# A change to a kernel

A Trainium2 kernel in raw Bass. Each change is traced through the code before it is run; then its result is given, and at the end why.

## The inputs

From the reference program:

~~~python
D_MODEL = 1024
BATCH = 1
SEQ = 512
DEPTH = 1
GRID_W = 64
CTX_LEN = 256
CHUNK = 128
RET_HEADS = 4
RET_DK = 128
RET_DV = 128
ML_HEADS = 4
ML_DH = 128
RET_W = RET_HEADS * RET_DK
RET_VW = RET_HEADS * RET_DV
ML_W = ML_HEADS * ML_DH
N_ML_GATES = 4 * ML_HEADS
FFN_HIDDEN = -((-8 * D_MODEL) // (3 * 256)) * 256
ROPE_BASE = 10000.0
EPS = 1e-6
IN_WIDTHS = (RET_W, RET_W, RET_VW, RET_VW, ML_W, ML_W, ML_W, ML_W, N_ML_GATES, D_MODEL, D_MODEL)
IN_COLS = sum(IN_WIDTHS)
DEPTH_2 = 4
N_MIXERS = 3
N_A = (DEPTH_2 + 2) // 3
N_B = (DEPTH_2 + 1) // 3
N_C = DEPTH_2 // 3
NORM_EPS = 1e-6
Q_BLOCK = 128
NEG_INF = -1e30
MOD_GAIN = 0.5
A_HEADS = 8
A_Q_RANK = 512
A_KV_RANK = 256
A_NOPE = 128
A_ROPE = 64
A_VDIM = 128
A_WIDTH = A_HEADS * A_VDIM
A_IN = A_Q_RANK + A_KV_RANK + A_ROPE + A_WIDTH
B_HEADS = 16
B_KV_HEADS = 4
B_GROUP = B_HEADS // B_KV_HEADS
B_HDIM = 64
B_WINDOW = 128
B_BLOCK = 128
B_WIDTH = B_HEADS * B_HDIM
B_KVW = B_KV_HEADS * B_HDIM
C_WIDTH = D_MODEL
def setup_inputs(seed=0):
    out = dict(first_inputs(seed))
    for name, value in second_inputs(seed + 1).items():
        if name != "x":
            out[name + "_2"] = value
    return out
def setup_inputs(seed=0):
    import zlib
    import numpy as np
    out = dict(_drawn_inputs(seed))
    spreads = {}
    factors = {'norm1_gain': 5.105,
     'norm2_gain': 8.0,
     'g_pre_2': 7.23,
     'g_post_2': 8.0,
     'a_g_q_2': 8.0,
     'a_g_kv_2': 8.0,
     'b_sink_2': 8.0,
     'c_conv_b_2': 5.258,
     'c_f_freq_2': 8.0}
    for name, (base, spread) in spreads.items():
        noise = np.random.default_rng([zlib.crc32(name.encode()), seed]).standard_normal(out[name].shape)
        drawn = base * np.exp(spread * noise) if base else spread * noise
        out[name] = __import__('jax').numpy.asarray(drawn.astype(out[name].dtype))
    for name, factor in factors.items():
        out[name] = (out[name] * factor).astype(out[name].dtype)
    return out
~~~

## The kernel

This version passes the check below. Parts that the changes do not touch are left out, as marked.

~~~python
import math
from collections import deque
from contextlib import ExitStack
import numpy as np
import concourse.bass as bass
from concourse import mybir
F32 = mybir.dt.float32
F32R = mybir.dt.float32r
ALU = mybir.AluOpType
ACT = mybir.ActivationFunctionType
AX = mybir.AxisListType
P = 128
# ... lines 13 to 33 left out
    def up(self, *names, by=1):
        if not self.counted:
            self.n += by
            for x in names:
                self.at[x] = self.n
                if isinstance(x, Place):
                    x.by = self
        return self.sem, by
    def of(self, name):
        return self.sem, self.at[name] if self.counted else self.at.get(name, 0)
# ... lines 44 to 49 left out
    def take(self):
        return Place(*self.free.popleft())
# ... lines 52 to 55 left out
    def drop(self, *places):
        for x in places:
            self.free.append((x.i, x))
class Gate:
    def __init__(self, engine):
        self.engine, self.top = engine, {}
    def wait_ge(self, sem, n):
        if n > self.top.get(sem.name, 0):
            self.top[sem.name] = n
            if self.engine is not None:
                self.engine.wait_ge(sem, n)
# ... lines 67 to 76 left out
def build_program(nc, I, O):
# ... lines 78 to 85 left out
    act = Signal(sem("act_stage_done"))
# ... lines 87 to 110 left out
    onesr = sb([P, P], F32R, name="onesr")
    zeror = sb([P, P], F32R, name="zeror")
    ident = sb([P, P], name="ident")
# ... lines 114 to 116 left out
    TMP = sb([P, NT, T], name="tmp")
# ... lines 118 to 120 left out
    ps = ctx.enter_context(nc.psum_tensor("ps", [P, 8, 512], F32))
# ... lines 122 to 125 left out
    s0 = ExitStack()
# ... lines 127 to 193 left out
    H2 = {1: [sb([P, NX], name="h2", stack=sC) for _ in range(2)], 0: [sb([P, NC_], name="h2c", stack=sC) for _ in range(2)]}
    W3 = [sb([P, 512], name="w3", stack=sC) for _ in range(2)]
    KF0 = sb([P, 4, 2, 2, 256], name="kf", stack=sC)
# ... lines 197 to 212 left out
    def col(name, i=0, n=1, p0=0, p1=P):
        a, _ = CAT[name]
        return cols[p0:p1, a + i:a + i + n]
# ... lines 216 to 223 left out
    banks, tmps = Ring(8), Ring(NT)
    mring, smr = Ring(NM), Ring(4)
    def stage(kind, *args):
        order.append((kind, args))
# ... lines 228 to 333 left out
    def wide_stages(n, nk, rhs, src, groups, evac, off=0, warm=()):
        gs = [Tile(nk, rhs, src, groups, off) for _ in range(n)]
        gs[0].warm = warm
# ... lines 337 to 381 left out
        bk = [banks.take() for _ in cs]
# ... lines 383 to 515 left out
        rs, bk, at = {}, {}, {}
# ... lines 517 to 584 left out
        bk = [banks.take() for _ in range(2)]
# ... lines 586 to 790 left out
    for half in range(2):
# ... lines 792 to 821 left out
        bk = [[banks.take()] for _ in range(2)]
# ... lines 823 to 828 left out
        sx, sc, both = normed(0)
# ... lines 830 to 898 left out
        bk, R = [banks.take()], tmps.take()
# ... lines 900 to 1130 left out
        bank = g.banks[i]
# ... lines 1132 to 1384 left out
    TAB = {1: HHf[:, 0:4096], 0: HHf[:, 4096:5120]}
# ... lines 1386 to 1399 left out
    def hyena(l, before, att_free):
        plain.update(i for i, x in enumerate(tiles) if isinstance(x, tuple) and x[0] in ("long", "short"))
        wt["limit"] = max(plain)
        def network(a, b, free):
# ... lines 1404 to 1408 left out
            stage("sine", a, 1, bk, n, i, j)
# ... lines 1410 to 1416 left out
            stage("sine", a, 2, bk, n, i, j)
            banks.drop(bk)
            tmps.drop(i)
            stage("net_split", a, n, j, free)
            tmps.drop(j)
            yield
        def conv(c):
            def evac(g):
                t = tmps.take()
                stage("conv3", c, g, t)
# ... lines 1427 to 1451 left out
        def spectra(m, following):
# ... lines 1453 to 1464 left out
            for half in range(2):
                for k in range(nt):
                    bk, t = banks.take(), tmps.take()
                    stage("filter", m, half, k, nt, bk, t, p, free)
# ... lines 1469 to 1475 left out
                for b in range(nt // 2):
# ... lines 1477 to 1482 left out
                    stage("kf", m, half, b, nt, seg, bk, kf_, kf_at[m], t, free)
# ... lines 1484 to 1486 left out
            spec[m] = (dve, ("kf", m, 1, nt // 2 - 1))
# ... lines 1488 to 1496 left out
        def convolve(m):
# ... lines 1498 to 1501 left out
            s0 = held[m, 0]
            for o in range(2):
                sl = [tmps.take() for _ in range(1 + seg)]
                stage("fold", m, o, n, s0, sl)
                yield
                for k in range(nt // 2):
                    bk = banks.take()
                    stage("z_turn", m, o, k, n, bk, sl, seg)
# ... lines 1510 to 1512 left out
                ib = [banks.take() for _ in range(1 + seg)]
                for f in range(nt):
                    bk = banks.take()
                    stage("forward", m, o, f, seg, bk)
                    if f:
                        stage("inverse", m, o, f - 1, seg, ib)
                    i, j = tmps.take(), tmps.take()
                    stage("spectrum", m, o, f, seg, bk, i, j, kf_, spec[m], kf_at[m] if o == 1 and f == nt - 1 else None)
                    banks.drop(bk)
                    tmps.drop(i, j)
                    yield
# ... lines 1524 to 1530 stand in the diff
                    kfr[seg].drop(kf_at[m])
                    stage("z_out", l, m, a, n, q, s0)
                    ups[seg].drop(s0)
                load_u(seg)
            yield
        def gate(c):
            def evac(g):
                box["g"] = g
                silu_evac(l, c)(g)
# ... lines 1540 to 1566 left out
        stage("tables_fill", 1)
        stage("tables_fill", 0)
# ... lines 1569 to 1594 left out
    before = mla(0, 0, enter_0, True, start_free)
    before = swa(1, before, tail(0))
    before = hyena(2, before, tail(1))
# ... lines 1598 to 1601 left out
    before = mla(3, 1, enter_3, False, tail(2))
# ... lines 1603 to 1607 left out
    def wait_all(w, *marks):
        for m in marks:
            if m is None:
                continue
            if isinstance(m, Place):
                w.wait_ge(*emptied(m))
            elif isinstance(m, tuple) and isinstance(m[0], Signal):
                w.wait_ge(*m[0].of(m[1]))
            else:
                wait_all(w, *m)
    def fold_at(n, sl, c):
        return TMP[:, sl[c].i, 0:n] if n == NX else TMP[:, sl[0].i, n * c:n * c + n]
    def inv_at(n, ib, c):
        return ps[:, ib[c].i, 0:n] if n == NX else ps[:, ib[0].i, n * c:n * c + n]
    def tensor_program(e, w):
# ... lines 1623 to 1626 left out
        def warm(place, *paced):
            w.wait_ge(*act.of("zeror"))
            w.wait_ge(*emptied(place))
            for mark, n in paced:
                wait_all(w, mark)
                for _ in range(n):
                    e.matmul(ps[:, place.i, :], zeror[:, :], onesr[:, 0:1].broadcast_to([P, 512]), start=True, stop=True)
# ... lines 1634 to 1653 left out
        def gain_sum(bk, j, t):
# ... lines 1655 to 1659 left out
            e.matmul(ps[:, bk.i, 0:NX], COEF[:, 15:16].broadcast_to([P, P]), TMP[:, t.i, NC_:T], start=False, stop=True).then_inc(*pe.up("gain_sum", j))
# ... lines 1661 to 1721 left out
        def ml_cols(bk):
            w.wait_ge(*dve.of("ml_a"))
            w.wait_ge(*pool.of("ident"))
            for tt in range(6):
# ... lines 1726 to 1728 left out
                x = e.transpose(ps[:, p.i, (tt % 4) * P:(tt % 4) * P + P], GT[:, tt * P:tt * P + P], ident[:, :])
                if tt in (3, 5):
                    x.then_inc(*pe.up(("ml_cols", tt // 4)))
        def row(r):
            return ident[:, r:r + 1].broadcast_to([P, P])
# ... lines 1734 to 1754 left out
        def ml_floors(b):
            w.wait_ge(*act.of("ml_floor"))
            w.wait_ge(*emptied(b))
            for j in range(4):
                x = e.transpose(ps[:, b.i, j * P:j * P + P], BC[:, NC_ + j * P:NC_ + j * P + P], ident[:, :])
# ... lines 1760 to 1823 left out
        def turn(u, c, n, b, p):
            w.wait_ge(*emptied(b))
            last = 2 * c + n == len(u["keys"])
            for s in range(2):
                w.wait_ge(*dve.of(("prob", u["l"], u["h"], u["qt"], s)))
                for q in range(n):
                    o = (2 * q + s) * P
                    x = e.transpose(ps[:, b.i, o:o + P], TMP[:, u["t"][s].i, (2 * c + q) * P:(2 * c + q + 1) * P], ident[:, :])
# ... lines 1832 to 1848 left out
            w.wait_ge(*s_fw.of("fw"))
            w.wait_ge(*emptied(bk))
            e.matmul(ps[0:64, bk.i, 0:n], FW[0:33, 0, :], TMP[0:33, z.i, 0:n], start=True, stop=True).then_inc(*pe.up(("net", a, 1), z))
        def net_2(a, n, j, bk):
            w.wait_ge(*act.of(("sine", a, 1)))
            w.wait_ge(*emptied(bk))
            e.matmul(ps[0:64, bk.i, 0:n], FW[:, 1, :], TMP[0:64, j.i, 0:n], start=True, stop=True).then_inc(*pe.up(("net", a, 2), j))
        def filter_(m, half, k, nt, bk, t, p, free):
            seg = 1 - m // 4
# ... lines 1858 to 1864 stand in the diff
            kr_ = kr_of(m)
            for k in range(nt):
                par, k2 = k // (nt // 2), k % (nt // 2)
                L = weights_at(g, k)
                if k2 == 0:
                    w.wait_ge(*emptied(bk[par]))
                x = e.matmul(ps[:, bk[par].i, :], L, kr_[:, 512 * k:512 * k + 512], start=k2 == 0, stop=k2 == nt // 2 - 1)
                if k < nt - 1:
                    done(x, g, k, False)
            x.then_inc(*pe.up(("tab", m, half, b), *[("w", i) for i in ends.get((g, nt - 1), [])]))
        def z_turn(m, o, k, n, bk, sl, seg):
# ... lines 1876 to 1879 left out
            for g in range(2):
                for c in range(2):
                    t = fold_at(n, sl, c)[:, h * g + k * P:h * g + k * P + P]
                    x = e.transpose(ps[:, bk.i, (2 * g + c) * P:(2 * g + c + 1) * P], t, ident[:, :])
# ... lines 1884 to 1897 left out
        def inverse(m, o, f, seg, ib):
# ... lines 1899 to 1901 left out
            w.wait_ge(*s_tab[2 * seg + 1].of(("inv", seg)))
            y = YR[seg][f % 2]
            for c in range(2):
                if f == 0:
                    wait_all(w, ib)
                for g in range(2):
                    first = g == 0 and (seg == 1 or c == 0)
                    last = g == 1 and (seg == 1 or c == 1)
                    x = e.matmul(inv_at(n, ib, c)[:, h * g:h * g + h], y[:, 256 * g + P * c:256 * g + P * c + P], table("inv", seg, g, f, 0, h),
                                 start=f == 0 and first, stop=f == nt - 1 and last)
            x.then_inc(*pe.up(("inv", m, o, f)))
        do = {"shift": shift, "zeros": zeros, "sum_squares": sum_squares, "gain_sum": gain_sum, "plain_sum": plain_sum, "product": product, "tokens": tokens, "r_score": r_score, "r_value": r_value,
              "head_sum": head_sum, "ml_cols": ml_cols, "ml_max": ml_max, "m_score": m_score, "m_value": m_value, "ml_floors": ml_floors, "m_den": m_den, "m_row": m_row,
              "out_sum": out_sum, "score": score, "turn": turn, "value": value, "net_in": net_in, "net_2": net_2, "filter": filter_,
              "tab": tab, "z_turn": z_turn, "forward": forward, "inverse": inverse}
# ... lines 1917 to 1919 left out
    def scalar_program(e, w):
        A = e.activation
        def begin():
# ... lines 1923 to 1929 left out
            A(onesr[:, :], ones[:, :], ACT.Copy)
            A(zeror[:, :], ones[:, :], ACT.Copy, scale=0.0).then_inc(*act.up("zeror"))
# ... lines 1932 to 1957 left out
        def weights(m):
# ... lines 1959 to 1964 left out
            A(WSLOT[i][0], raw[:, m % NR, :], ACT.Copy).then_inc(*whi.up(m))
        def coef1():
            w.wait_ge(*s_cols.of("cols"))
            A(LGT, col("decay", 0, 8), ACT.Abs).then_inc(*act.up("lg0"))
# ... lines 1969 to 1975 left out
        def split(g, b, src, hi, lo, scale, name, place, extra=None):
            wait_all(w, (pe, g), place, extra)
            A(hi, src, ACT.Copy, scale=1.0 if scale is None else scale).then_inc(*act.up(name))
        def rope(g, b, src, cs, cs_mark, scale, swap, j, m, name):
            wait_all(w, (pe, g), m)
            A(TMP[:, m.i, 0:src.shape[1]], src, ACT.Copy).then_inc(*act.up(("rope", name), b))
        def rope_split(m, n, hi, lo, name, free):
            wait_all(w, (dve, ("roped", name)), free)
            A(hi, TMP[:, m.i, 0:n], ACT.Copy).then_inc(*act.up(name))
        def evict(g, b, src, dst, scale, name, place):
            wait_all(w, (pe, g), place)
            A(dst, src, ACT.Copy, scale=scale).then_inc(*act.up(name, b))
        def rope_plain(g, b, src, scale, j, m, dst, name, place):
            wait_all(w, (pe, g), j)
            for d, s, c in SW64:
                x = A(TMP[d:d + c, j.i, 0:NX], src[s:s + c, :], ACT.Copy, scale=scale)
# ... lines 1992 to 2002 left out
        def r_out(h, o):
            wait_all(w, (pe, ("r_value", h, 5)), h0)
            A(F[:, h, 0:NX], ps[:, o.i, :], ACT.Copy).then_inc(*act.up(("r_out", h), o))
# ... lines 2006 to 2018 left out
        def gates(g, bk, t):
            wait_all(w, (pe, g), t)
            for i, (a, b) in enumerate(SEGS):
                A(TMP[:, t.i, a:b], ps[:, bk[i].i, 0:b - a], ACT.Identity, bias=col("gate_b")).then_inc(*act.up(("gates", i), bk[i]))
# ... lines 2023 to 2034 left out
        def ml_max(h, d, b):
# ... lines 2036 to 2042 left out
            A(MBB[:, h % 2, d, :], ps[:, b.i, :], ACT.Copy).then_inc(*act.up(("mb", h, d), b))
# ... lines 2044 to 2060 left out
        def m_row(h, d, b, m):
            w.wait_ge(*pe.of(("m_row", h, d)))
            A(TMP[:, m.i, 0:NX], ps[:, b.i, :], ACT.Copy).then_inc(*act.up(("m_row", h, d), b))
# ... lines 2064 to 2066 left out
        def y_split(h):
# ... lines 2068 to 2070 left out
            A(YP[0][:, h, :], F[:, h, 0:NX], ACT.Copy).then_inc(*act.up(("y", h)))
# ... lines 2072 to 2076 left out
        def merge_split(c, g):
            wait_all(w, (dve, ("merge", c)), (pe, g))
            A(HH[:, c, 0:NX], F[:, c, 0:NX], ACT.Copy, scale=0.5).then_inc(*act.up(("Hm", c)))
# ... lines 2080 to 2082 left out
        def ffn_split(half, jj, t):
# ... lines 2084 to 2086 left out
            A(HB[0][:, jj, :], TMP[:, t.i, 0:NX], ACT.Copy).then_inc(*act.up(("hid", half, jj)))
        def setup2(t):
            w.wait_ge(*pool.of("ident"))
            A(identr[:, :], ident[:, :], ACT.Copy).then_inc(*act.up("identr"))
            w.wait_ge(*s_ptmp[t.i].of("amask"))
            A(MSK2[:, :], TMP[:, t.i, 0:384], ACT.Copy).then_inc(*act.up("setup2", t))
        def cq(l, c, g, free):
            wait_all(w, (pe, g), free)
            for i, ((a, b), p) in enumerate(zip(g.groups, g.banks)):
                A(CQ[:, c, a:b], ps[:, p.i, 0:b - a], ACT.Copy).then_inc(*act.up(("cq", l, c, a), p))
        def rope_raw(g, b, src, m, r, dst, name):
            wait_all(w, (pe, g), r)
            for d, s, c in SW32:
                x = A(TMP[d:d + c, r.i, 0:NX], src[s:s + c, :], ACT.Copy)
            x.then_inc(*act.up(("rot", name)))
        def raw_copy(g, b, src, dst, name):
            wait_all(w, (pe, g), cq_free[name[1]])
            A(dst, src, ACT.Copy).then_inc(*act.up(name, b))
# ... lines 2105 to 2109 left out
        def half(l, k, a, hlast):
            wait_all(w, hlast, (act, ("krc", l)) if k == 6 else None, (dve, ("kr", l) if k == 6 else ("latent", l, k)))
            A(HH[:, k, a:T], CQ[:, k, a:T], ACT.Copy).then_inc(*act.up(("half", l, k)))
# ... lines 2113 to 2122 left out
        def turn(u, c, n, b, p):
            wait_all(w, (pe, ("turn", u["l"], u["h"], u["qt"], c)), p, u["ptfree"])
            A(PT[:, p.i, 0:256 * n], ps[:, b.i, 0:256 * n], ACT.Copy).then_inc(*act.up(("pt", u["l"], u["h"], u["qt"], c), b))
        def stack(g, src, dst, name, free):
            wait_all(w, (pe, g) if g else (dve, ("roped", name)), free)
            for s in range(2):
                x = A(dst[0:64, s, :], src[64 * s:64 * s + 64, :], ACT.Copy)
            x.then_inc(*act.up(name))
        def v_twice(l, g, b, i, free):
            wait_all(w, (pe, g), free)
            for d in range(2):
                out = V4[:, 2 * i:2 * i + 2, :].rearrange("p a (h d c) -> p (a h) d c", h=4, d=2)[:, :, d, :]
                x = A(out, ps[:, b.i, :].rearrange("p (a c) -> p a c", c=64), ACT.Copy)
            x.then_inc(*act.up(("v2", l, 0, i), b))
        def o_split(l, k, a, b, src, att_end):
            wait_all(w, src, att_end)
            A(HH[:, k, a:b], F[:, k, a:b], ACT.Copy).then_inc(*act.up(("o", l, k)))
        def out_take(l, k, a, b, g, j, att_end):
            wait_all(w, (pe, g), (dve, ("o", l, k)))
            for (c0, c1), p in zip(g.groups, g.banks):
                A(F[:, k, c0:c1], ps[:, p.i, 0:c1 - c0], ACT.Copy).then_inc(*act.up(("oc", l, k, c0), p))
# ... lines 2144 to 2147 left out
        def sine(a, n_, bk, n, i, j):
            w.wait_ge(*dve.of(("sine", a, n_)))
            A(TMP[0:64, j.i, 0:n], TMP[0:64, i.i, 0:n], ACT.Sin).then_inc(*act.up(("sine", a, n_), i))
        def net_split(a, n, j, free):
            wait_all(w, (act, ("sine", a, 2)), free)
            for half in range(2):
                for r in range(2):
                    for odd in range(2):
                        x = A(H2[int(a > 0)][half][64 * r:64 * r + 64, odd * (n // 2):(odd + 1) * (n // 2)], TMP[0:64, j.i, odd:n:2],
                              ACT.Copy, scale=1.0 - 2.0 * half * (1 - r))
            x.then_inc(*act.up(("net", a), j))
        def conv3(c, g, t):
            cw, _ = CAT["conv_w"]
            wait_all(w, (pe, g), t)
            for (a, b), p in zip(g.groups, g.banks):
                A(TMP[:, t.i, a:b], ps[:, p.i, 0:b - a], ACT.Identity, scale=cols[:, cw + 24 + c:cw + 25 + c],
                  bias=col("conv_b", c)).then_inc(*act.up(("cv", c, a)))
        def filter_(m, half_, k, nt, bk, t, p, free):
            wait_all(w, (s_del[p.i], m), (s_tc, "tc"), t)
            A(TMP[:, t.i, 0:256], DEL[p.i][:, :], ACT.Exp, scale=TC[:, (2 if m < 4 else 0) + k:(3 if m < 4 else 1) + k]).then_inc(*act.up(("dec", m, half_, k)))
        def kf(m, half_, b, nt, seg, bk, kf_, place, t, free):
            wait_all(w, (pe, ("tab", m, half_, b)), t)
            out, src = TMP[:, t.i, 0:512], ps[:, bk[0].i, :]
            if half_ == 0:
                x = A(out, src, ACT.Copy, scale=0.5 / SEG[seg][1])
            else:
                x = A(out, src, ACT.Identity, scale=col("sig", 1 - seg))
            x.then_inc(*act.up(("ke", m, half_, b)))
        def tables_fill(seg):
# ... lines 2177 to 2179 left out
            for name, nk, nb in (("fwd", h // P, 1), ("inv", 1, h // P)):
                w.wait_ge(*s_tab[2 * seg + (name == "inv")].of((name, seg)))
                for g in range(2):
                    for k in range(nk if name == "fwd" else nb):
                        for odd in range(2):
                            if name == "fwd":
                                dst, src = table(name, seg, g, k, h, n), table(name, seg, 1 - g, k, 0, h)
                            else:
                                dst, src = table(name, seg, g, k + nb, 0, h), table(name, seg, 1 - g, k, 0, h)
# ... lines 2189 to 2194 stand in the diff
        do = {"begin": begin, "square": square, "rstd": rstd, "norm_a": norm_a, "weights": weights, "coef1": coef1, "cond2s": cond2s,
              "split": split, "rope": rope, "rope_split": rope_split, "evict": evict, "rope_plain": rope_plain, "decay": decay, "r_out": r_out,
              "head_sq": head_sq, "head_rstd": head_rstd, "ret_gate": ret_gate, "gates": gates, "ml_logf": ml_logf, "ml_cols": ml_cols, "ml_max": ml_max,
# ... lines 2198 to 2204 stand in the diff
    def vector_program(e, w):
        TT, TS, STT = e.tensor_tensor, e.tensor_scalar, e.scalar_tensor_tensor
        def modulate(buf, c, both, junk_free, last):
            if junk_free:
                w.wait_ge(*dve.of(junk_free))
            x = e.tensor_tensor_reduce(junk[:, :], buf, cb[:, 0, :], 1.0, 0.0, ALU.mult, ALU.add, MODX[:, c:c + 1])
            if not both:
                return x.then_inc(*dve.up(("junk", c), *last))
            x.then_inc(*dve.up(("junk", c)))
            w.wait_ge(*dve.of(("junk", c)))
            return e.tensor_tensor_reduce(buf, buf, cb[:, 1, :], 1.0, 0.0, ALU.mult, ALU.add, MODC[:, c:c + 1]).then_inc(*dve.up(("modc", c), *last))
        def begin():
            w.wait_ge(*act.of("cc"))
            STT(CC[:, 16:32], CC[:, 16:32], 1.0, CC[:, 0:16], ALU.add, ALU.mult).then_inc(*dve.up("cc0"))
            w.wait_ge(*dve.of("cc0"))
            TS(CC[:, 16:32], CC[:, 16:32], 0.5, None, ALU.mult).then_inc(*dve.up("cc"))
            for n in range(4):
# ... lines 2222 to 2224 left out
                STT(t, t, 1.0, c, ALU.add, ALU.mult).then_inc(*dve.up(("cb0", n)))
# ... lines 2226 to 2244 left out
        def cond2s(n, t):
# ... lines 2246 to 2248 left out
            STT(x, x, 1.0, c, ALU.add, ALU.mult).then_inc(*dve.up(("cb2s", n)))
            w.wait_ge(*dve.of(("cb2s", n)))
            TS(c, x, 0.5, None, ALU.mult).then_inc(*dve.up(("cb2", n), t))
        def coef1():
            w.wait_ge(*s_cols.of("cols"))
            w.wait_ge(*pe.of(("shift", 7)))
            pb = ps[:, b_shift.i, 0:16].rearrange("p (k c) -> p k c", c=2)
            TT(MODX[:, 0:8], pb[:, :, 0], cols[:, ba:ba + 8], ALU.add)
            TT(MODC[:, 0:8], pb[:, :, 1], cols[:, ba:ba + 8], ALU.add).then_inc(*dve.up("sh1", b_shift))
# ... lines 2258 to 2261 left out
            STT(COEF[:, 0:8], MODX[:, 8:16], 1.0, col("g1", 0, 8), ALU.add, ALU.mult)
            STT(COEF[:, 8:16], MODC[:, 8:16], 1.0, col("g1", 0, 8), ALU.add, ALU.mult).then_inc(*dve.up("coef1"))
            w.wait_ge(*dve.of("coef1"))
            w.wait_ge(*act.of("lg2"))
            STT(LG, col("decay", 0, 8), 0.0, LGT, ALU.min, ALU.subtract).then_inc(*dve.up("lg"))
        def norm_a(gen, k, src, segs, A_, B_, coef, off, R, rname, hfree, t):
            wait_all(w, src, coef, rname, t)
            for s, (a, b) in enumerate(segs):
                x = STT(TMP[:, t.i, a:b], F[:, k, a:b], A_[s][:, k:k + 1], TMP[:, R.i, a:b], ALU.mult, ALU.mult)
                x.then_inc(*dve.up(("na", gen, k, s)))
        def norm_b(gen, k, segs, B_, off, t, *last):
            for s, (a, b) in enumerate(segs):
                w.wait_ge(*act.of(("hh", gen, k, s)))
                w.wait_ge(*dve.of(("na", gen, k, s)))
                x = STT(HL[:, k, a - off:b - off], TMP[:, t.i, a:b], B_[s][:, k:k + 1], HH[:, k, a - off:b - off].bitcast(F32), ALU.add, ALU.subtract)
                if s == len(segs) - 1:
                    x.then_inc(*dve.up(("H", gen, k), t, *last))
        def weights_lo(m):
# ... lines 2280 to 2283 left out
            TT(lo, raw[:, m % NR, :], hi.bitcast(F32), ALU.subtract).then_inc(*wlo.up(m))
        def split(g, b, src, hi, lo, scale, name, place, extra=None):
            w.wait_ge(*act.of(name))
            if scale is None:
                x = TT(lo, src, hi.bitcast(F32), ALU.subtract)
            else:
                x = STT(lo, src, scale, hi.bitcast(F32), ALU.mult, ALU.subtract)
# ... lines 2291 to 2299 left out
        def rope_split_lo(m, n, hi, lo, name):
            w.wait_ge(*act.of(name))
            TT(lo, TMP[:, m.i, 0:n], hi.bitcast(F32), ALU.subtract).then_inc(*dve.up(name, m))
        def rope_plain(g, b, src, scale, j, m, dst, name, place):
            rot, tm = TMP[:, j.i, 0:NX], TMP[:, m.i, 0:NX]
            wait_all(w, (act, ("rot", name)), (s_cs, "cs"), m)
            STT(tm, src, scale, CS[:, 0, :], ALU.mult, ALU.mult).then_inc(*dve.up(("rope0", name), b))
# ... lines 2307 to 2335 left out
        def head_scale(f, scale, i):
            w.wait_ge(*act.of(("rstd", ("hn", f))))
            STT(F[:, f, 0:NX], F[:, f, 0:NX], scale, TMP[:, i.i, 0:NX], ALU.mult, ALU.mult).then_inc(*dve.up(("hn", f), i))
        def ret_gate(c, g, b, t):
            tm = TMP[:, t.i, 0:NX]
            w.wait_ge(*act.of(("rg", c)))
            STT(tm, tm, 1.0, ps[:, b.i, :], ALU.add, ALU.mult).then_inc(*dve.up(("rg", c), b))
            w.wait_ge(*dve.of(("rg", c)))
            w.wait_ge(*dve.of(("hn", c)))
            STT(F[:, c, 0:NX], tm, 0.5, F[:, c, 0:NX], ALU.mult, ALU.mult).then_inc(*dve.up(("ret_y", c), t))
        def ml_logf(rt, i, lf):
            wait_all(w, (act, "lf2"), lf)
            STT(TMP[:, lf.i, :], TMP[:, rt.i, :], 0.0, TMP[:, i.i, :], ALU.min, ALU.subtract).then_inc(*dve.up("lf", i))
        def scan(out, x, init, o):
            return e.tensor_tensor_scan(out, x, x, init, o, ALU.bypass)
        def both(dst, src, s0, o, name, *more):
            q = 64 + s0
            scan(dst[64:68, 0:NC_][:, ::-1], src[q:q + 4, 0:NC_][:, ::-1], 0.0, o).then_inc(*dve.up(name + "0"))
            scan(dst[0:4, :], src[s0:s0 + 4, :], 0.0, o)
            w.wait_ge(*dve.of(name + "0"))
            scan(dst[64:68, NC_:T][:, ::-1], src[q:q + 4, NC_:T][:, ::-1], dst[64:68, 0:1], o).then_inc(*dve.up(name, *more))
        def ml_scan(rt, lf):
# ... lines 2358 to 2365 left out
            TT(GT[:, :], RAW, BC[:, :], ALU.subtract).then_inc(*dve.up("ml_a", rt))
# ... lines 2367 to 2378 left out
        def m_score(h, t, d, kb, qb, b, m, span):
# ... lines 2380 to 2384 left out
            TS(TMP[:, m.i, dg:dg + P], MBB[:, h % 2, d, dg:dg + P], ac, 0.0, ALU.subtract, ALU.max).then_inc(*dve.up(("md", h, t, d)))
# ... lines 2386 to 2414 left out
        def m_inv(h, b, m):
# ... lines 2416 to 2420 left out
            STT(c, ps[:, b.i, 0:8], -1.0, FCOL[:, h, :, :].rearrange("p d j -> p (d j)"), ALU.mult, ALU.max).then_inc(*dve.up(("m0", h)))
# ... lines 2422 to 2443 left out
        def ml_gate(c, g, b, t):
            w.wait_ge(*act.of(("mo", c)))
            w.wait_ge(*dve.of(("ml_o", c)))
            STT(F[:, 4 + c, 0:NX], TMP[:, t.i, 0:NX], 1.0, F[:, 4 + c, 0:NX], ALU.add, ALU.mult).then_inc(*dve.up(("ml_gate", c), t))
        def y_split(h):
            w.wait_ge(*act.of(("y", h)))
            TT(YP[1][:, h, :], F[:, h, 0:NX], YP[0][:, h, :].bitcast(F32), ALU.subtract).then_inc(*dve.up(("y", h)))
        def merge(c, u, t):
            for i in range(2):
# ... lines 2453 to 2455 left out
                STT(tm, tm, 1.0, ps[:, u[i].banks[0].i, :], ALU.add, ALU.mult).then_inc(*dve.up(("mg", c, i), u[i].banks[0]))
# ... lines 2457 to 2461 left out
        def merge_split(c, g):
            w.wait_ge(*act.of(("Hm", c)))
            w.wait_ge(*dve.of(("merge", c)))
            STT(HL[:, c, 0:NX], F[:, c, 0:NX], 0.5, HH[:, c, 0:NX].bitcast(F32), ALU.mult, ALU.subtract).then_inc(*dve.up(("Hm", c)))
        def residual1(c, g, b, t):
            wait_all(w, (pe, g), (s_ptmp[t.i], ("x0", c)), (dve, ("modsum", "g1")), (dve, ("Hm", c)))
            STT(F[:, c, NC_:T], ps[:, b.i, :], MODX[:, 16 + c:17 + c], TMP[:, t.i, 0:NX], ALU.mult, ALU.add).then_inc(*dve.up(("x1", c), b, t))
        def coef2():
            w.wait_ge(*dve.of(("modsum", "g2")))
            STT(COEF[:, 0:8], MODX[:, 32:40], 1.0, col("g2", 0, 8), ALU.add, ALU.mult).then_inc(*dve.up("coef2"))
        def ffn_gate(half, jj, u, t):
# ... lines 2473 to 2475 left out
            STT(tm, tm, 1.0, ps[:, bg.i, :], ALU.add, ALU.mult).then_inc(*dve.up(("fg", half, jj), bg))
            w.wait_ge(*dve.of(("fg", half, jj)))
            w.wait_ge(*pe.of(u[1]))
            STT(tm, tm, 0.5, ps[:, bu.i, :], ALU.mult, ALU.mult).then_inc(*dve.up(("fu", half, jj), bu))
        def ffn_split(half, jj, t):
            w.wait_ge(*act.of(("hid", half, jj)))
            TT(HB[1][:, jj, :], TMP[:, t.i, 0:NX], HB[0][:, jj, :].bitcast(F32), ALU.subtract).then_inc(*dve.up(("hid", half, jj), t))
        def ffn_out(half, c, g, b):
            wait_all(w, (pe, g), (dve, ("ffn", 0, c) if half else ("x1", c)), (dve, ("H", 1, 7)))
            STT(F[:, c, NC_:T], ps[:, b.i, :], MODX[:, 40 + c:41 + c], F[:, c, NC_:T], ALU.mult, ALU.add).then_inc(*dve.up(("ffn", half, c), b))
        def final_gain(k, R, last):
# ... lines 2487 to 2489 left out
            STT(F[:, k, NC_:T], F[:, k, NC_:T], col("gf", k), TMP[:, R.i, NC_:T], ALU.mult, ALU.mult).then_inc(*dve.up(("xf", k), *last))
        def coef_gain():
            gf, x = col("gf", 0, 8), COEF[:, 8:16]
# ... lines 2493 to 2497 left out
        def square_add(c, sums, t):
# ... lines 2499 to 2506 left out
            else:
                for i in range(2):
                    w.wait_ge(*dve.of(("sqa", i, c - 1)))
                STT(a, x, g, a, ALU.mult, ALU.add).then_inc(*dve.up(("sqa", 0, c)))
                TT(b, b, x, ALU.add).then_inc(*dve.up(("sqa", 1, c), t))
        def setup2(t):
            TS(NSINK[:, :], col("sink", 0, 16), -1.0, None, ALU.mult).then_inc(*dve.up("nsink"))
        def coef_in(l):
            c0, c = 48 + 24 * l, 32 + 32 * l
            w.wait_ge(*dve.of(("modsum", f"sc{l}")))
            STT(COEF[:, c:c + 8], MODX[:, c0 + 8:c0 + 16], 1.0, col("g_pre", 8 * l, 8), ALU.add, ALU.mult)
            STT(COEF[:, c + 8:c + 16], MODC[:, c0 + 8:c0 + 16], 1.0, col("g_pre", 8 * l, 8), ALU.add, ALU.mult).then_inc(*dve.up(("coef_in", l)))
        def coef_out(l):
            c0, c = 48 + 24 * l, 48 + 32 * l
            w.wait_ge(*dve.of(("modsum", f"ga{l}")))
            TT(COEF[:, c:c + 8], MODX[:, c0 + 16:c0 + 24], col("g_post", 8 * l, 8), ALU.mult)
            TT(COEF[:, c + 8:c + 16], MODC[:, c0 + 16:c0 + 24], col("g_post", 8 * l, 8), ALU.mult).then_inc(*dve.up(("coef_out", l)))
        def o_split(l, k, a, b, src, att_end):
            w.wait_ge(*act.of(("o", l, k)))
            wait_all(w, src)
            TT(HL[:, k, a:b], F[:, k, a:b], HH[:, k, a:b].bitcast(F32), ALU.subtract).then_inc(*dve.up(("o", l, k)))
# ... lines 2528 to 2531 left out
        def out_add(l, k, a, b, R, last):
# ... lines 2533 to 2535 left out
            STT(F[:, k, a:b], F[:, k, a:b], COEF[:, c + k:c + k + 1], TMP[:, R.i, a:b], ALU.mult, ALU.mult).then_inc(
# ... lines 2537 to 2548 left out
        def latent(l, k, a, b, gain, R, rid, segs, last):
# ... lines 2550 to 2552 left out
            STT(CQ[:, k, a:b], CQ[:, k, a:b], gain, TMP[:, R.i, a:b], ALU.mult, ALU.mult).then_inc(*dve.up(("latent", l, k), *last))
# ... lines 2554 to 2562 left out
        def half(l, k, a, hlast):
            w.wait_ge(*act.of(("half", l, k)))
            TT(HL[:, k, a:T], CQ[:, k, a:T], HH[:, k, a:T].bitcast(F32), ALU.subtract).then_inc(*dve.up(("half", l, k)))
# ... lines 2566 to 2570 left out
        def bias(u, s, sm):
# ... lines 2572 to 2576 left out
            else:
                sink = NSINK[:, 2 * h:2 * h + 2]
                w.wait_ge(*dve.of("nsink"))
                STT(S_[:, 2 + s:3 + s], S_[:, s:s + 1], -u["scale"], sink[:, s:s + 1], ALU.mult, ALU.min).then_inc(*dve.up(("mx", l, h, qt, s)))
                if s:
                    w.wait_ge(*dve.of(("mx", l, h, qt, 1)))
                    TT(S_[:, 6:8], S_[:, 2:4], sink, ALU.subtract).then_inc(*dve.up(("sk", l, h, qt)))
# ... lines 2584 to 2596 left out
        def stack_lo(src, dst, name, b):
            w.wait_ge(*act.of(name))
            for s in range(2):
                x = TT(dst[64:128, s, :], src[64 * s:64 * s + 64, :], dst[0:64, s, :].bitcast(F32), ALU.subtract)
            x.then_inc(*dve.up(name, b))
        def take(u):
            l, h, q0, n = u["l"], u["h"], u["q0"], u["n"]
            a, p = q0 * P, u["box"]["b"]
            w.wait_ge(*pe.of(("value", l, h, u["qt"], (len(u["keys"]) - 1) // 2)))
            for x, _ in u["segs"]:
                w.wait_ge(*dve.of(("silu", l, h, x)))
            if u["kind"] == "swa":
                for hh in range(2):
                    f = F[64 * hh:64 * hh + 64, h, a:a + n * P].rearrange("p (q c) -> p q c", c=P)
                    o = ps[64 * hh:64 * hh + 64, p.i, 0:256 * n].rearrange("p (q h c) -> p q h c", h=2, c=P)[:, :, hh, :]
                    x = TT(f, f, o, ALU.mult)
            else:
                x = TT(F[:, h, a:a + 256 * n], F[:, h, a:a + 256 * n], ps[:, p.i, 0:256 * n], ALU.mult)
            x.then_inc(*dve.up(("take", l, h, q0), p))
        def sine(a, n_, bk, n, i, j):
            y, k = TMP[0:64, i.i, 0:n], TMP[0:64, j.i, 0:n]
            wait_all(w, (pe, ("net", a, n_)), i, j)
            TS(y, ps[0:64, bk.i, 0:n], col("f_b1" if n_ == 1 else "f_b2", p1=64), col("f_freq", p1=64), ALU.add, ALU.mult).then_inc(*dve.up(("s0", a, n_), bk))
            w.wait_ge(*dve.of(("s0", a, n_)))
# ... lines 2621 to 2623 left out
            for q, c in enumerate((6.28125, 0.0019350051879882812, 3.0199159819e-07)):
                w.wait_ge(*dve.of((f"s{2 + q}", a, n_)))
                STT(y, k, -c, y, ALU.mult, ALU.add).then_inc(*dve.up((f"s{3 + q}", a, n_)))
            w.wait_ge(*dve.of(("s5", a, n_)))
            TS(y, y, 3.1415925, -3.1415925, ALU.min, ALU.max).then_inc(*dve.up(("sine", a, n_)))
        def conv3(c, g, t):
            cw, _ = CAT["conv_w"]
            for (a, b), p in zip(g.groups, g.banks):
                n, tm, pb = b - a, TMP[:, t.i, a:b], ps[:, p.i, :]
                w.wait_ge(*act.of(("cv", c, a)))
                STT(tm[:, 1:n], pb[:, 0:n - 1], cols[:, cw + c:cw + c + 1], tm[:, 1:n], ALU.mult, ALU.add).then_inc(*dve.up(("cw", c, a)))
                w.wait_ge(*dve.of(("cw", c, a)))
                x = STT(tm[:, 0:n - 1], pb[:, 1:n], cols[:, cw + 48 + c:cw + 49 + c], tm[:, 0:n - 1], ALU.mult, ALU.add)
                x.then_inc(*dve.up(("conv3", c, g.groups[0][0]), p))
        def filter_(m, half_, k, nt, bk, t, p, free):
            w.wait_ge(*act.of(("dec", m, half_, k)))
            w.wait_ge(*pe.of(("filter", m, half_, k)))
            wait_all(w, free)
            dec = TMP[:, t.i, 0:256].rearrange("p (o c) -> p o c", o=1).broadcast_to([P, 2, 256])
            x = TT(kr_of(m)[:, 512 * k:512 * k + 512].rearrange("p (o c) -> p o c", o=2), ps[:, bk.i, :].rearrange("p (o c) -> p o c", o=2), dec, ALU.mult)
            x.then_inc(*dve.up(("filt", m, half_, k), bk, t))
        def kf(m, half_, b, nt, seg, bk, kf_, place, t, free):
# ... lines 2646 to 2649 left out
            odd = ps[:, bk[1].i, :].rearrange("p (o c) -> p o c", o=2)
            for i, sign in enumerate((1.0, -1.0)):
                c = (SG[:, 3 - seg:4 - seg] if i else col("sig", 1 - seg)) if half_ else sign * 0.5 / SEG[seg][1]
                x = STT(kf_[:, b + i * (nt // 2), :, half_, :], odd, c, even, ALU.mult, ALU.add)
            x.then_inc(*dve.up(("kf", m, half_, b), *bk, t))
        def fw_in(free):
            wait_all(w, free)
            for i in range(2):
                TS(SG[:, i:i + 1], col("sig"), (1 - 2 * i) * 2.0 * NX, None, ALU.mult)
            TS(SG[:, 2:4], col("sig", 0, 2), -1.0, None, ALU.mult).then_inc(*dve.up("signs"))
        def fold(m, o, n, s, sl):
# ... lines 2661 to 2663 left out
            for g in range(2):
                x = TT(fold_at(n, sl, 0)[:, h * g:h * g + h], u[:, 0:h], u[:, h:n][:, ::-1], (ALU.add, ALU.subtract)[g])
            x.then_inc(*dve.up(("fold", m, o)))
        def spectrum(m, o, f, seg, bk, i, j, kf_, tkf, done):
            k2 = kf_[:, f, o, :, :]
            pb = ps[:, bk.i, :].rearrange("p (a b) -> p a b", a=2)
            m1, m2, y = TMP[:, i.i, 0:512], TMP[:, j.i, 0:512], YR[seg][f % 2]
            wait_all(w, (pe, ("fwd", m, o, f)), tkf, i, j)
            TT(m2.rearrange("p (a b) -> p a b", a=2), pb[:, ::-1, :], k2, ALU.mult).then_inc(*dve.up(("sp2", m, o, f)))
            TT(m1.rearrange("p (a b) -> p a b", a=2), pb, k2, ALU.mult).then_inc(*dve.up(("sp1", m, o, f), bk, *([done] if done else [])))
            if f > 1:
                w.wait_ge(*pe.of(("inv", m, o, f - 2)))
            w.wait_ge(*dve.of(("sp2", m, o, f)))
# ... lines 2677 to 2683 stand in the diff
            w.wait_ge(*dve.of(("fold", m, o)))
# ... lines 2685 to 2698 stand in the diff
                TT(uu[c], uu[c], US[seg][gs.i][:, c, :], ALU.mult).then_inc(*dve.up(("conv", m, o, c), *([gs] if c else [])))
        def z_out(l, m, a, n, q, s0):
            for c in range(2):
                i = 2 * q + c
                w.wait_ge(*dve.of(("conv", m, 1, c)))
                w.wait_ge(*dve.of(("silu", l, i, a)))
                TT(F[:, i, a:a + n], F[:, i, a:a + n], US[1 - m // 4][s0.i][:, c, :], ALU.mult).then_inc(*dve.up(("z_out", m, c), *([s0] if c else [])))
        do = {"begin": begin, "early": early, "mod": mod, "modsum": modsum, "cond2s": cond2s, "coef1": coef1, "norm_a": norm_a,
              "norm_b": norm_b, "weights_lo": weights_lo, "split": split, "rope_add": rope_add, "rope_split_lo": rope_split_lo,
# ... lines 2708 to 2713 left out
              "sine": sine, "conv3": conv3, "filter": filter_, "kf": kf, "fw_in": fw_in, "fold": fold,
              "spectrum": spectrum, "conv_out": conv_out, "z_out": z_out}
# ... lines 2716 to 2718 left out
    def pool_program(e, w):
        def begin():
            e.memset(ones[:, :], 1.0).then_inc(*pool.up("ones"))
            e.memset(ident[:, :], 0.0).then_inc(*pool.up("ident0"))
# ... lines 2723 to 2729 left out
            e.affine_select(out=ident[:, :], in_=ident[:, :], compare_op=ALU.not_equal, fill=1.0, base=0, pattern=[[-1, P]],
                            channel_multiplier=1).then_inc(*pool.up("ident"))
# ... lines 2732 to 2755 left out
        def fw_in(free):
# ... lines 2757 to 2759 left out
            for a, b in SEGS:
                nt, at = (b - a) // P, a // P
                for k in range(nt):
                    odd, k2 = k // (nt // 2), k % (nt // 2)
                    for r in range(2):
                        c = t0 + at + 2 * k2 + r
                        e.dma_start(TC[64 * r:64 * r + 64, at + k:at + k + 1], I["cols"][odd:P:2, c:c + 1], allow_slow_non_contiguous=True).then_inc(*s_tc.up("tc", by=16))
        def conv3_park(c, t, a, b):
            w.wait_ge(*dve.of(("conv3", c, a)))
            e.dma_start(upark[c, :, a:b], TMP[:, t.i, a:b]).then_inc(*s_up[t.i].up(t, *(("up", c, x) for x in (0, NC_) if a <= x < b), by=16))
        def fold(m, o, n, s, sl):
# ... lines 2771 to 2773 left out
            for g in range(2):
                x = e.tensor_tensor(fold_at(n, sl, 1)[:, h * g:h * g + h], u[:, 0:h], u[:, h:n][:, ::-1], (ALU.add, ALU.subtract)[g])
# ... lines 2776 to 2781 left out
    def sync_program(e, w):
# ... lines 2783 to 2796 left out
        def tile_parts(m):
# ... lines 2798 to 2815 left out
            for odd in range(2):
                for r in range(2):
                    for i in range(2):
                        if s[0] == "long":
                            dst = out[64 * r:64 * r + 64, :].rearrange("p (b k f) -> p b k f", b=2, k=4)[:, :, 2 * odd + i, :]
                            src = wall[232 + 2 * s[1] + i][odd:P:2, 512 * r:512 * r + 256].rearrange("p (b f) -> p b f", b=2)
                        else:
                            dst = out[64 * r:64 * r + 64, (2 * i + odd) * P:(2 * i + odd + 1) * P]
                            src = wall[244][odd:P:2, 512 * i + 256 * r:512 * i + 256 * r + P]
# ... lines 2825 to 2848 left out
        def w3_in(m, p, free):
            c0 = 256 * (m % 4)
            wait_all(w, p, free)
            for i in range(2):
                e.dma_start(W3[p.i][64 * i:64 * i + 64, :].rearrange("p (o c) -> p o c", o=2), I["w3"][:, 2 * i:2 * i + 2, c0:c0 + 256]).then_inc(
# ... lines 2854 to 2862 left out
        def tables_in(seg):
# ... lines 2864 to 2866 left out
            fwd, inv = TAB[seg][:, 0:2 * nk * n], TAB[seg][:, 2 * nk * n:4 * nk * n]
            e.dma_start(fwd.rearrange("p (g f) -> p g f", f=n)[:, :, 0:h], I[f"fwd{seg}"].rearrange("p (g f) -> p g f", f=n)[:, :, 0:h]).then_inc(
                *s_tab[2 * seg].up(("fwd", seg), by=16))
            e.dma_start(inv.rearrange("p (g f) -> p g f", g=2)[:, :, 0:nk * h], I[f"inv{seg}"].rearrange("p (g f) -> p g f", g=2)[:, :, 0:nk * h]).then_inc(
                *s_tab[2 * seg + 1].up(("inv", seg), by=16))
# ... lines 2872 to 2899 left out
def constants():
# ... lines 2901 to 2906 left out
    def angles(n_tok, n_freq, step, per):
# ... lines 2908 to 2910 left out
        inv = np.float32(10000.0) ** (-np.arange(0, n_freq * step, step, dtype=np.float32) / np.float32(per))
        ang = np.concatenate([r[:, None] * inv, c[:, None] * inv], -1).T
# ... lines 2913 to 2917 left out
    return {"rel": rel.astype(f), "mask": mask.astype(f), "rope1": table(angles(NX, 32, 1, 32), 1).astype(f),
            **half_tables(1, NX), **half_tables(0, NC_),
            "zt": np.concatenate([network_inputs(NC_), network_inputs(NX)], 1).astype(f),
            "delta": np.broadcast_to(np.abs(np.linspace(math.log(1e-2) / 1.5, math.log(1e-2) / 0.3, D, dtype=f))[None], (P, D)).astype(f),
# ... lines 2922 to 2961 left out
    for half in range(2):
# ... lines 2963 to 3109 left out
~~~

## The check

Each version is built for the chip and then run in the instruction-level simulator with its race detector on. The run must end, and the outputs must be finite and agree with the reference within bounds. A version can fail by a data race, a semaphore race, a deadlock, NaN or inf, wrong values, a read of memory that it has not written, or a refusal by the build. The simulator fills memory that was never written with NaN and refuses most reads of bytes that still belong to an earlier tile.

## Change 1, to the kernel above

~~~diff
--- before.py
+++ after.py
@@ -1524,7 +1524,9 @@
                 stage("inverse", m, o, nt - 1, seg, ib)
                 yield
                 gs = held[m, 1 + o]
-                stage("conv_out", m, o, n, seg, q, s0, gs, ib)
+                t = tmps.take()
+                stage("conv_out", m, o, n, seg, q, s0, gs, ib, t)
+                tmps.drop(t)
                 banks.drop(*ib)
                 ups[seg].drop(gs)
                 if o == 1:
@@ -1858,7 +1860,13 @@
             w.wait_ge(*s_w3[p.i].of(m))
             w.wait_ge(*act.of(("net", SEG[seg][0])))
             w.wait_ge(*emptied(bk))
-            x = e.matmul(ps[:, bk.i, :], H2[seg][half][:, k * P:k * P + P], W3[p.i][:, :], start=True, stop=True)
+            at_zero = half == 0 and k == 0
+            if at_zero:
+                e.matmul(ps[:, bk.i, :], zeror[:, :], onesr[:, 0:1].broadcast_to([P, 512]), start=True, stop=False)
+                for i in range(4):
+                    r = 8 * (i // 2) + 2 * (m % 4) + i % 2
+                    e.matmul(ps[0:1, bk.i, i * P:i * P + P], col("fbias", r), ident[:, :], start=False, stop=False)
+            x = e.matmul(ps[:, bk.i, :], H2[seg][half][:, k * P:k * P + P], W3[p.i][:, :], start=not at_zero, stop=True)
             x.then_inc(*pe.up(("filter", m, half, k), *([p] if half and k == nt - 1 else [])))
         def tab(m, half, b, g, bk, nt):
             w.wait_ge(*dve.of(("filt", m, half, nt - 1)))
@@ -2189,6 +2197,11 @@
                             i = int((g == 1) != (odd == 0))
                             x = A(dst[:, odd:h:2], src[:, odd:h:2], ACT.Identity, scale=SG[:, i:i + 1])
             x.then_inc(*act.up(("tables", seg)))
+        def conv_out(m, o, n, seg, q, s0, gs, ib, t):
+            wait_all(w, (pe, ("inv", m, o, n // P - 1)), t)
+            h = n // 2
+            for c in range(2):
+                A(TMP[:, t.i, h * c:h * c + h], inv_at(n, ib, c)[:, h:n], ACT.Copy).then_inc(*act.up(("odd", m, o, c)))
         def z_turn(m, o, k, n, bk, sl, seg):
             w.wait_ge(*pe.of(("zt", m, o, k)))
             A(ZT[seg][:, 512 * k:512 * k + 512], ps[:, bk.i, :], ACT.Copy).then_inc(*act.up(("z", m, o, k), bk))
@@ -2198,7 +2211,7 @@
               "m_score": m_score, "m_row": m_row, "ml_gate": ml_gate, "y_split": y_split, "merge": merge,
               "merge_split": merge_split, "ffn_gate": ffn_gate, "ffn_split": ffn_split, "setup2": setup2, "cq": cq, "rope_raw": rope_raw,
               "raw_copy": raw_copy, "silu": silu, "half": half, "exp": exp, "turn": turn, "stack": stack, "v_twice": v_twice, "o_split": o_split, "out_take": out_take,
-              "sine": sine, "net_split": net_split, "conv3": conv3, "filter": filter_, "kf": kf, "tables_fill": tables_fill, "z_turn": z_turn}
+              "sine": sine, "net_split": net_split, "conv3": conv3, "filter": filter_, "kf": kf, "tables_fill": tables_fill, "z_turn": z_turn, "conv_out": conv_out}
         for kind, args in order:
             if kind in do:
                 do[kind](*args)
@@ -2677,7 +2690,7 @@
             TT(y[:, 256:512], m2[:, 0:256], m2[:, 256:512], ALU.add).then_inc(*dve.up(("sp3", m, o, f), j))
             w.wait_ge(*dve.of(("sp1", m, o, f)))
             TT(y[:, 0:256], m1[:, 0:256], m1[:, 256:512], ALU.subtract).then_inc(*dve.up(("y", m, o, f), i))
-        def conv_out(m, o, n, seg, q, s0, gs, ib):
+        def conv_out(m, o, n, seg, q, s0, gs, ib, t):
             h, nt = n // 2, n // P
             w.wait_ge(*pe.of(("inv", m, o, nt - 1)))
             w.wait_ge(*pool.of(("fold", m, o)))
@@ -2685,14 +2698,11 @@
             w.wait_ge(*s_u[s0.i + 3 * (1 - seg)].of(("in", s0)))
             uu = [US[seg][s0.i][:, c, :] for c in range(2)]
             for c in range(2):
-                u, pb, fb = uu[c], inv_at(n, ib, c), col("fbias", 8 * o + 2 * q + c)
-                STT(u[:, 0:h], u[:, 0:h], fb, pb[:, 0:h], ALU.mult, ALU.add)
-                STT(u[:, h:n], u[:, h:n], fb, pb[:, 0:h][:, ::-1], ALU.mult, ALU.add).then_inc(*dve.up(("co", m, o, c)))
-            for c in range(2):
                 u, pb = uu[c], inv_at(n, ib, c)
-                w.wait_ge(*dve.of(("co", m, o, c)))
-                TT(u[:, 0:h], u[:, 0:h], pb[:, h:n], ALU.add)
-                TT(u[:, h:n], u[:, h:n], pb[:, h:n][:, ::-1], ALU.subtract).then_inc(*dve.up(("cp", m, o, c), *(ib if c else [])))
+                odd = TMP[:, t.i, h * c:h * c + h]
+                w.wait_ge(*act.of(("odd", m, o, c)))
+                TT(u[:, 0:h], pb[:, 0:h], odd, ALU.add)
+                TT(u[:, h:n], pb[:, 0:h][:, ::-1], odd[:, ::-1], ALU.subtract).then_inc(*dve.up(("cp", m, o, c), *([*ib, t] if c else [])))
             for c in range(2):
                 w.wait_ge(*dve.of(("cp", m, o, c)))
                 w.wait_ge(*s_u[gs.i + 3 * (1 - seg)].of(("in", gs)))
~~~

### Trace

1. Hunks in order.
 - `convolve`: takes one TMP slot `t` around `conv_out`, passes it and drops it.
 - PE `filter_`: for `half == 0 and k == 0`, a zero matmul opens bank `bk`, then four one-row matmuls of `col("fbias", r)` against `ident`; the filter matmul then has `start=False`.
 - ACT: new `conv_out`, copying columns h:n of each inverse result from PSUM to TMP slot `t`, with mark `("odd", m, o, c)`; the `do` table gains it.
 - DVE `conv_out`: takes `t`, loses the two `STT`s with `fbias` and the `("co", ...)` marks, and combines PSUM columns 0:h with the TMP copy. `("cp", ...)` now also releases `t`.

2. Does the bias land in the right columns? The filter bank is laid out `"p (o c)"`, o=2, c=256. Block i covers 128i to 128i+127. For m=1: i=0 gives r=2, i=1 gives r=3, i=2 gives r=10, i=3 gives r=11. The removed lines used `8 * o + 2 * q + c`, with q=1 the same four. The matmul has K=128, M=1, N=128: row 0, column j gets `fbias[j, r]`. Indices agree if q is m % 4, which `c0 = 256 * (m % 4)` supports.

3. Is row 0 of k=0 time zero? `net_split` writes even times first, so column 0 of H2 is time 0. TC partition 0 of tile 0 comes from row 0 of its first column. The decay there should be exp(0)=1, but the constants in `cols` are left out. In half 1 a lag-zero term belongs to the sine part and vanishes, so `half == 0` alone is consistent with the even/odd scheme.

4. Is the accumulation sound? The zero matmul has `start=True`, M=128, N=512: it clears the bank's written bits over four quadrants, writes zeros and sets the bits. The four row matmuls name partition 0 and find their bits set, so they add. The last one adds over the whole bank. The Trainium skill's PSUM page states that a matmul without the first flag adds where the bit is set. One group is open in the bank, so this closes.

5. Who wrote the new PE operands? `zeror` and `onesr` come from ACT `begin`; PE waits `act.of(("net", SEG[seg][0]))`, a later count of the same signal. ACT `coef1` waits `s_cols.of("cols")` before that mark, so `cols` is ordered too. `ident` was waited for through `pool.of("ident")` in `ml_cols`, earlier on PE. Both operands of the row matmul are SBUF and appear to be F32; the zero matmul has the form already used in `warm`.

6. Is the amplitude right? The filter goes on to `kf`, scaled by `0.5 / SEG[seg][1]`, and through tables whose amplitude is in left-out lines. Whether a unit added at lag zero returns as one unit cannot be settled from print: it depends on those tables and on whether the reference averages both directions. The term also now passes through the transforms. This remains a value risk without a deciding line.

7. Slot `t`. ACT waits `t`; DVE releases it in `("cp", m, o, 1)`, after both `odd` reads. Size: h*c+h is 512 at most for n=512, within T. In the loop `i, j` are dropped before `t` is taken, so demand at that point is no higher than two trips earlier. Order of stages is the same in every engine, so no cycle appears.

8. Does dropping `co` lose an ordering? `co` ordered the write of `u` before its second read-modify-write. Now `u` is only written, each half once, and the multiply waits `("cp", m, o, c)`. Pool's read of `u` is covered by `pool.of(("fold", m, o))`, and DVE's by the `fold` wait. Each `TT` has one PSUM input and one SBUF input; reversed SBUF reads are ordinary patterns. This closes.

9. Which PSUM banks do ACT and DVE touch together in the long segment? n=NX=512, `ib` has 1+seg=2 banks, and `inv_at` gives `ps[:, ib[c].i, 0:n]`. ACT copies bank ib[0] columns 256:512, increments odd 0, then copies ib[1]. DVE after odd 0 reads ib[0] columns 0:256 while ACT is on ib[1]: different banks. For c=1 DVE waits odd 1, after which ACT has no access left to ib[1]. Clean.

10. The short segment, m=4 to 7: seg=0, n=256, h=128, and `ib = [banks.take() for _ in range(1 + seg)]` is one bank. `inv_at` yields `ps[:, ib[0].i, n * c:n * c + n]`. ACT c=0 reads columns 128:256 and increments `("odd", m, o, 0)`. ACT c=1 then reads columns 384:512 of the same bank, all 128 partitions, with no wait in between.

11. What holds DVE during that second copy? Its wait for c=0 is `act.of(("odd", m, o, 0))` only. Once that count arrives, `TT(u[:, 0:h], pb[:, 0:h], odd, ALU.add)` reads columns 0:128 of ib[0]. The other DVE waits that come earlier (`inv`, `fold`, the load of `s0`) do not involve odd 1. So the ACT read of c=1 and the DVE reads of c=0 are unordered on one bank and all four quadrants.

12. Do two reads at disjoint columns matter? The Trainium skill's PSUM page says that two different engines on one bank and quadrant at once collide, ScalarE reads against VectorE reads included, whether or not bytes overlap; it reports an error and wrong data. Printed code shows the care taken elsewhere: `kf` gives ACT `bk[0]` and DVE `bk[1]`, and `conv3` waits per bank. Nothing similar covers the single short-segment bank.

13. Is the overlap likely in time? ACT's second copy directly follows its first in the same queue with no semaphore to meet, and DVE is released by the first. Unless DVE is delayed by other work, both run at once. For o=0 and o=1 and each of four m, the chance recurs.

14. Weighing: slots, marks, operands and accumulation close. Two matters remain: the unordered same-bank accesses of ACT and DVE in the short segment, shown by printed lines, and the scale and rounding of the bias, which rest on unseen tables. The first is met during the run, before outputs are compared. The forecast is a PSUM bank conflict, with wrong values as the second possibility and a pass if the detector leaves read against read alone.

Verdict before the run: it fails with a data race (chance of passing: 24 in 100).

### Result

The version failed with a data race.

~~~text
PsumBankConflict: PSUM bank conflict (core 0): DVE READ(ps) and the earlier Activation READ(ps) both use PSUM bank 2, partitions 0-31, and nothing orders them: the earlier instruction is Activation instruction #1431 and engine DVE is only synchronized with Activation instructions through #1430.
Prior Instruction I-4388 : ACT Activation out=[dt.float32@tmp_16_set+3968:[[4608, 128], [1, 128]]] in=[dt.float32@ps_set+1408:[[4096, 128], [1, 128]], 0, 1, 0] func=ActivationFunctionType.Copy  update:S[act_stage_done]++1
Current Instruction I-9793 : DVE TensorTensor wait:S[act_stage_done]>=1116 out=[dt.float32@hl_plain_22_set+4096:[[6144, 128], [1, 128]]] in=[dt.float32@ps_set+1024:[[4096, 128], [1, 128]], dt.float32@tmp_16_set+3840:[[4608, 128], [1, 128]]] op=AluOpType.add 
~~~

## Trying a fix

Steps 10 to 12 found it. The ACT read at `ps_set+1408` is bank 2, column 384, so `c=1` (instruction #1431). The DVE read at `ps_set+1024` is column 0, `c=0`, released by count 1116, through #1430. The short segment must wait for `("odd", m, o, 1)`.

~~~diff
--- before.py
+++ after.py
@@ -2701,5 +2701,5 @@
                 u, pb = uu[c], inv_at(n, ib, c)
                 odd = TMP[:, t.i, h * c:h * c + h]
-                w.wait_ge(*act.of(("odd", m, o, c)))
+                w.wait_ge(*act.of(("odd", m, o, c if seg else 1)))
                 TT(u[:, 0:h], pb[:, 0:h], odd, ALU.add)
                 TT(u[:, h:n], pb[:, 0:h][:, ::-1], odd[:, ::-1], ALU.subtract).then_inc(*dve.up(("cp", m, o, c), *([*ib, t] if c else [])))
~~~

In the short segment DVE now starts only after both ACT copies have left the single bank; the long segment keeps its two banks and its per-bank waits. ACT's copies wait for PE and for slot `t`, never for this DVE stage, so no cycle is added. No count or space total changes. The main risk is the one of step 6: the bias amplitude through `0.5 / SEG[seg][1]` and tables left out, which the bank conflict may have hidden. Chance of passing: 66 in 100.

The patched version passed the check.

The run confirms that awaiting both ACT copies in the short segment ends the conflict, and that no further fault shows in the simulator; the patched version was not run on a chip. This cures the fault: the wait now covers both reads of the shared bank. It gives up the overlap of DVE's first sum with ACT's second copy there. The amplitude risk in the forecast did not come about within the check's bounds.

## Why change 1 failed

The rule is the Trainium skill's PSUM page: two engines on one bank and quadrant at the same time collide, ScalarE read against VectorE read included, at disjoint columns too. The kernel before the change had no ACT copy here; after `inv`, DVE alone read the bank, and its queue kept those reads apart. A chip would be harmed where the reads overlap: the page measured errors and wrong data.

The trace in hindsight. Steps 10 to 12 decided it, and they hold. Steps 3 and 6 left time zero and amplitude open because the constants and tables are not printed; step 2 leaned on `q`, also left out. The patched version keeps the bias matmuls unchanged and passes, so their values hold within the check's bounds in the simulator. Step 14's doubt whether the detector would leave two reads alone is settled: it refuses them.

To carry over. When a second engine is given part of a PSUM read, map each engine's slices to banks and quadrants for every segment size, and check that no two accesses of different engines to one bank and quadrant are left unordered, reads at disjoint columns included.
